# A change to a kernel

A Trainium2 kernel in raw Bass. Each change is traced through the code before it is run; then its result is given, and at the end why.

## The inputs

From the reference program:

~~~python
D_MODEL = 1024
BATCH = 1
SEQ = 256
DEPTH = 2
N_HEADS = 16
N_KV_HEADS = 4
HEAD_DIM = D_MODEL // N_HEADS
KV_GROUP = N_HEADS // N_KV_HEADS
QKV_DIM = (N_HEADS + 2 * N_KV_HEADS) * HEAD_DIM
SCALE = HEAD_DIM ** -0.5
GRID_W = 64
ROPE_THETA = 10000.0
ROPE_AXIS_DIM = HEAD_DIM // 2
Q_BLOCK = 128
WINDOW = 128
N_MIXERS = 2
N_REL_BUCKETS = 32
REL_MAX_DIST = 128
N_GROUPS = 4
EXPERTS_PER_GROUP = 4
N_EXPERTS = N_GROUPS * EXPERTS_PER_GROUP
TOP_K_IN_GROUP = 2
D_EXPERT = D_MODEL // 2
NORM_EPS = 1e-6
NEG_INF = -1e30
kernel_name = 'hybrid_axial_window_gqa_hier_moe_encoder'
_drawn_inputs = setup_inputs
def setup_inputs(seed: int = 0) -> dict:
    key = jax.random.key(seed)
    ks = jax.random.split(key, 16)
    f32 = jnp.float32
    nrm = lambda k, shape, scale: jax.random.normal(k, shape, f32) * scale
    return {
        'x': nrm(ks[0], (BATCH, SEQ, D_MODEL), 1.0),
        'ln_mix': 1.0 + nrm(ks[1], (DEPTH, D_MODEL), 0.02),
        'w_qkv': nrm(ks[2], (DEPTH, D_MODEL, QKV_DIM), D_MODEL ** -0.5),
        'q_norm': 1.0 + nrm(ks[3], (DEPTH, HEAD_DIM), 0.02),
        'k_norm': 1.0 + nrm(ks[4], (DEPTH, HEAD_DIM), 0.02),
        'w_o': nrm(ks[5], (DEPTH, N_HEADS * HEAD_DIM, D_MODEL), (N_HEADS * HEAD_DIM) ** -0.5),
        'rel_bias': nrm(ks[6], (N_HEADS, N_REL_BUCKETS), 0.5),
        'sinks': nrm(ks[7], (DEPTH // N_MIXERS, N_HEADS), 0.5),
        'ln_ffn': 1.0 + nrm(ks[8], (DEPTH, D_MODEL), 0.02),
        'w_group': nrm(ks[9], (DEPTH, D_MODEL, N_GROUPS), D_MODEL ** -0.5),
        'w_expert': nrm(ks[10], (DEPTH, D_MODEL, N_EXPERTS), D_MODEL ** -0.5),
        'w1': nrm(ks[11], (DEPTH, N_EXPERTS, D_MODEL, D_EXPERT), D_MODEL ** -0.5),
        'w3': nrm(ks[12], (DEPTH, N_EXPERTS, D_MODEL, D_EXPERT), D_MODEL ** -0.5),
        'w2': nrm(ks[13], (DEPTH, N_EXPERTS, D_EXPERT, D_MODEL), D_EXPERT ** -0.5),
    }
def setup_inputs(seed=0):
    import zlib
    import numpy as np
    out = dict(_drawn_inputs(seed))
    spreads = {}
    factors = {'ln_mix': 8.0, 'q_norm': 3.485, 'k_norm': 8.0, 'sinks': 8.0}
    for name, (base, spread) in spreads.items():
        noise = np.random.default_rng([zlib.crc32(name.encode()), seed]).standard_normal(out[name].shape)
        drawn = base * np.exp(spread * noise) if base else spread * noise
        out[name] = __import__('jax').numpy.asarray(drawn.astype(out[name].dtype))
    for name, factor in factors.items():
        out[name] = (out[name] * factor).astype(out[name].dtype)
    return out
~~~

## The kernel

This version passes the check below. Parts that the changes do not touch are left out, as marked.

~~~python
from contextlib import ExitStack
import concourse.bass as bass
import numpy as np
from concourse import mybir
F32 = mybir.dt.float32
I32 = mybir.dt.int32
ALU = mybir.AluOpType
ACT = mybir.ActivationFunctionType
AX = mybir.AxisListType.X
P = 128
D = 1024
SEQ = 256
TT = SEQ // P
KB = D // P
DEPTH = 2
HEADS, KV_HEADS, HD = 16, 4, 64
# ... lines 17 to 23 left out
GROUPS, PER_GROUP = 4, 4
EXPERTS = GROUPS * PER_GROUP
DE = 512
FB = DE // P
PAIRS = EXPERTS // 2
SLOTS = 64
ROUNDS = SEQ // SLOTS
UNIT = 4096
LOGITS = GROUPS + EXPERTS
REL = 2 * SEQ
STEPS = 2 * TT
SLICES = 2 * STEPS
DUOS = 2 * SLICES
def shape_constants():
    i = np.arange(P)
    ident = np.eye(P, dtype=np.float32)
    before = (i[:, None] < i[None, :]).astype(np.float32)
    slot = np.broadcast_to(np.arange(SLOTS, dtype=np.float32), (P, SLOTS))
    group = np.broadcast_to(np.arange(EXPERTS, dtype=np.float32) // PER_GROUP, (P, EXPERTS))
    half = HD // 4
# ... lines 44 to 60 left out
def encoder(nc, x, ln_mix, w_qkv, q_norm, k_norm, w_o, rel_bias, sinks, ln_ffn, w_group, w_expert,
            w1, w3, w2, table, spread, out):
    with ExitStack() as ctx:
        def sb(name, shape, dt=F32):
            return ctx.enter_context(nc.sbuf_tensor(name, shape, dt))
        def sem(name):
            return ctx.enter_context(nc.semaphore(name))
        x_sb = sb("x_sb", [P, TT, D])
        ring = sb("ring", [P, 6, UNIT])
        attw = sb("attw", [P, 5, UNIT])
# ... lines 71 to 73 left out
        ones = sb("ones", [P, P])
        ropet = sb("ropet", [P, 2, 2, TT, HD])
        wr = sb("wr", [P, KB, LOGITS])
        gqk = sb("gqk", [P, DEPTH, 2, HD])
        gains = sb("gains", [P, 2 * DEPTH, KB])
# ... lines 79 to 82 left out
        flag = sb("flag", [P, DEPTH], I32)
        ps = ctx.enter_context(nc.psum_tensor("ps", [P, 8, 512], F32))
        bias_dram = nc.dram_tensor("bias_rows", (HEADS, REL), F32, kind="Internal").ap()
        o = 0
        ident, o = consts[:, o:o + P], o + P
        flip, o = consts[:, o:o + P], o + P
        before, o = consts[:, o:o + P], o + P
        slot_no, o = consts[:, o:o + SLOTS], o + SLOTS
        group_no, o = consts[:, o:o + EXPERTS], o + EXPERTS
        rope_raw = consts[:, o:TABLE].rearrange("p (w t a s) -> p w t a s", w=2, t=TT, a=2)
        def ring_w13(which, e):
            return ring[:, 2 * which + e, :].rearrange("p (k f) -> p k f", k=KB)
        def ring_w2(e):
# ... lines 96 to 116 stand in the diff
        rel_rows = work[0:HEADS, 128:128 + BUCKETS]
        rel_t = posm[0:BUCKETS + 1, 0, :]
        xg = work[:, 0:1024].rearrange("p (k s) -> p k s", k=KB)
        y_sb = work[:, 1024:2048]
        h_sb = work[:, 2048:2560]
        hT = work[:, 2560:3072].rearrange("p (k s) -> p k s", k=FB)
# ... lines 123 to 125 left out
        rt = [work[:, 2048 + 64 * n:2112 + 64 * n] for n in range(14)]
# ... lines 127 to 130 left out
        mx, nb, sm, sd, se, rc, rs = (stat[:, 42 + 4 * n:46 + 4 * n].rearrange("p (b h) -> p b h", b=2) for n in range(7))
        x_landed = [sem(f"x_landed{tt}") for tt in range(TT)]
        table_landed, small_landed = sem("table_landed"), sem("small_landed")
        turn_landed, spread_landed, wr_landed = sem("turn_landed"), sem("spread_landed"), sem("wr_landed")
# ... lines 135 to 141 stand in the diff
        bias_made, bias_copied, rope_ready = sem("bias_made"), sem("bias_copied"), sem("rope_ready")
        squared, ms_ready, root_ready, rstd_ready = sem("squared"), sem("ms_ready"), sem("root_ready"), sem("rstd_ready")
        xt_done, xt_copied = sem("xt_done"), sem("xt_copied")
        qkv_done, sq_done, hms_ready, hroot_ready = sem("qkv_done"), sem("sq_done"), sem("hms_ready"), sem("hroot_ready")
        qkn_ready, turned, turn_copied = sem("qkn_ready"), sem("turned"), sem("turn_copied")
        scored, max_ready, exp_done, p_ready = sem("scored"), sem("max_ready"), sem("exp_done"), sem("p_ready")
        pt_done, pt_copied, pv_done, o_copied = sem("pt_done"), sem("pt_copied"), sem("pv_done"), sem("o_copied")
        wo_done, attn_added = sem("wo_done"), sem("attn_added")
        logits_done, exp_in, exp_out, sel_ready = sem("logits_done"), sem("exp_in"), sem("exp_out"), sem("sel_ready")
        pos_done, routed, flag_ready = sem("pos_done"), sem("routed"), sem("flag_ready")
        moe_out_dve, moe_out_act = sem("moe_out_dve"), sem("moe_out_act")
        dve_step, act_step = sem("dve_step"), sem("act_step")
        class MoeSems:
            def __init__(self, tag, credit):
# ... lines 156 to 161 left out
                self.w1_used = sem(tag + "w1_used")
                self.w3_used = sem(tag + "w3_used")
# ... lines 164 to 167 left out
                self.w2_used = sem(tag + "w2_used")
                self.y0_copied = sem(tag + "y0_copied")
                self.y1_copied = sem(tag + "y1_copied")
                self.scattered = sem(tag + "scattered")
                self.credit = credit
# ... lines 173 to 179 stand in the diff
        w2v = w2.rearrange("l e (k p) f -> l e p k f", p=P)
        def more_rounds(eng, L):
            eng.wait_ge(flag_ready, L + 1)
            return eng.value_load(flag[0:1, L:L + 1], min_val=0, max_val=1) > 0
        block = ctx.enter_context(nc.Block())
        @block.sync
        def _(sp):
            def load_wqkv(L, u):
                c = (NQ, 0, 512)[u]
                src = w_qkv[L].rearrange("(k p) f -> p k f", p=P)[:, :, c:c + 512]
                if u == 0:
                    for kh in range(2):
                        sp.dma_start(wqkv[u][:, 4 * kh:4 * kh + 4, :], src[:, 4 * kh:4 * kh + 4, :]).then_inc(wkv_landed[kh], 16)
                else:
                    sp.dma_start(wqkv[u], src).then_inc(wq_landed[u - 1], 16)
            def load_wo(L, a):
                wov = w_o[L].rearrange("(a c j d) f -> c d a j f", a=2, c=2, j=4)
                for c in range(2):
                    sp.dma_start(wo[HD * c:HD * c + HD, 4 * a:4 * a + 4, :], wov[c, :, a]).then_inc(wo_landed, 16)
            def load_unit(L, pair, u, landed, dst=None):
                view = (w1v, w3v, w2v)[u // 2]
# ... lines 201 to 215 stand in the diff
            sp.dma_start(rel_rows, rel_bias).then_inc(turn_landed, 16)
            sp.dma_start(x_sb[:, 1, :], xv[:, 1, :]).then_inc(x_landed[1], 16)
            load_wqkv(0, 0)
            load_wqkv(0, 1)
            sp.wait_ge(bias_copied, 1)
            sp.dma_start(bias_dram, bias_rows).then_inc(bias_written, 16)
# ... lines 222 to 259 stand in the diff
                            sp.wait_ge(extra[L].w2_used, r * (2 * PAIRS) + 2 * i + 1)
                            for u in range(6):
# ... lines 262 to 268 stand in the diff
                else:
                    sp.wait_ge(moe_out_act, 2 * DEPTH)
                sp.dma_start(out.rearrange("b (t p) d -> p (b t) d", p=P)[:, tt, :],
                             x_sb[:, tt, :]).then_inc(out_written, 16)
            sp.wait_ge(out_written, 16 * TT)
        @block.gpsimd
        def _(pool):
            def load_router(L):
                pool.dma_start(wr[:, :, 0:GROUPS], w_group[L].rearrange("(k p) g -> p k g", p=P)).then_inc(wr_landed, 16)
                pool.dma_start(wr[:, :, GROUPS:LOGITS], w_expert[L].rearrange("(k p) g -> p k g", p=P)).then_inc(wr_landed, 16)
            for L in range(DEPTH):
                for w, g in enumerate((q_norm, k_norm)):
                    pool.dma_start(gqk[:, L, w, :], g[L:L + 1, :].broadcast_to([P, HD])).then_inc(small_landed, 16)
# ... lines 282 to 286 left out
            pool.wait_ge(qkv_done, 6 * (DEPTH - 1) + 2)
            pool.wait_ge(qkn_ready, 6 * (DEPTH - 1))
            for u in range(DUOS):
                s, b = divmod(u, 4)
                tt, a = divmod(s, 2)
                c, jj = b % 2, b // 2
# ... lines 293 to 297 left out
                pool.dma_start(bias_sb[b], tile).then_inc(bias_landed[b], 16)
        @block.scalar
        def _(act):
# ... lines 301 to 319 left out
            for L in range(DEPTH):
                square_x(2 * L)
                if L == 0:
                    act.wait_ge(bias_made, 1)
                    act.copy(bias_rows, ps[0:HEADS, 3, 0:REL]).then_inc(bias_copied, 1)
                for g in range(6):
                    nh = KV_HEADS if g < 2 else 8
                    act.wait_ge(qkv_done, 6 * L + g + 1)
# ... lines 328 to 333 left out
                    act.activation(sq[:, 0:nh * HD], ps[:, g, 0:nh * HD], ACT.Square).then_inc(sq_done, 1)
                    act.wait_ge(hms_ready, 6 * L + g + 1)
                    act.activation(hr[:, 0:nh], hm[:, 0:nh], ACT.Sqrt).then_inc(hroot_ready, 1)
                    if g == 3:
                        act.wait_ge(turned, 5 * L + 1)
                        act.copy(kT.rearrange("p a t -> p (a t)"), ps[:, 6, :]).then_inc(turn_copied, 1)
                    if g == 4:
                        act.wait_ge(turned, 5 * L + 2)
                        act.copy(qT[:, 0, 0].rearrange("p j q -> p (j q)"), ps[:, 7, :]).then_inc(turn_copied, 1)
                for n, (a, tt) in enumerate(((0, 1), (1, 0), (1, 1))):
# ... lines 344 to 355 stand in the diff
                    if u >= 4:
                        act.wait_ge(pt_done, DUOS * L + u - 3)
                    for h in range(2):
                        src, scale = (ps[:, u % 4, 256 * h:256 * h + 256], SCALE) if L == 0 else (prob[:, u % 4, h, :], 1.0)
                        last = act.activation(prob[:, u % 4, h, :], src, ACT.Exp, bias=nb[:, u % 2, h:h + 1],
                                              scale=scale, accum_out=sm[:, u % 2, h:h + 1])
                    if L == 1:
                        last = act.activation(se[:, u % 2, :], sd[:, u % 2, :], ACT.Exp)
                    last.then_inc(exp_done, 1)
# ... lines 365 to 369 left out
                for n in range(2):
                    act.wait_ge(exp_in, 2 * L + n + 1)
                    if n == 0:
                        act.activation(rt[8][:, 0:TT * GROUPS], rt[8][:, 0:TT * GROUPS], ACT.Exp).then_inc(exp_out, 1)
                    else:
                        act.activation(rt[9][:, 0:TT], rt[9][:, 0:TT], ACT.Exp).then_inc(exp_out, 1)
                def moe_pair(m, R, i):
                    n = PAIRS * R + i
                    act.wait_ge(m.w1_used, n + 1)
                    act.activation(h_sb, ps[:, 6, :], ACT.Silu).then_inc(m.silu_done, 1)
                    act.wait_ge(m.ht_done, n + 1)
                    act.copy(hT.rearrange("p k s -> p (k s)"), ps[:, 6, :]).then_inc(m.ht_copied, 1)
                    act.wait_ge(m.pc_turned, n + 1)
                    act.copy(pcT.rearrange("p t c -> p (t c)"), ps[:, 5, 0:TT * P]).then_inc(m.pct_copied, 1)
                    act.wait_ge(m.w2_used, 2 * n + 2 + m.credit)
                    act.copy(y_sb[:, 512:1024], ps[:, 5, :]).then_inc(m.y1_copied, 1)
                with act.Fori(0, PAIRS) as i:
                    moe_pair(main, L, i)
                with act.If(more_rounds(act, L)):
# ... lines 389 to 391 left out
                    act.wait_ge(extra[L].scattered, (ROUNDS - 1) * PAIRS)
                act.wait_ge(main.scattered, PAIRS * (L + 1))
                for half in range(2):
                    act.copy(x_sb[:, 1, 512 * half:512 * half + 512], ps[:, 2 + half, :]).then_inc(moe_out_act, 1)
        @block.vector
        def _(dve):
            steps = [0]
            def step(ins):
                steps[0] += 1
                ins.then_inc(dve_step, 1)
                dve.wait_ge(dve_step, steps[0])
# ... lines 403 to 405 left out
            dve.tensor_copy(gains.rearrange("p n k -> p (n k)"), ps[:, 0, 0:2 * DEPTH * KB]).then_inc(gains_ready, 1)
            dve.tensor_copy(rel_t[0:BUCKETS, :], ps[0:BUCKETS, 0, 64:64 + HEADS]).then_inc(gains_ready, 1)
            dve.wait_ge(gains_ready, 2)
            def make_rotary_tables():
                dve.wait_ge(small_landed, SMALL)
                dve.wait_ge(table_landed, 16)
                for w in range(2):
                    g = gqk[:, 0, w, :].rearrange("p (a f s) -> p a f s", a=2, f=2)
                    for tt in range(TT):
                        for f in range(2):
                            dve.tensor_tensor(ropet[:, w, 0, tt, :].rearrange("p (a f s) -> p a f s", a=2, f=2)[:, :, f, :],
                                              g[:, :, f, :], rope_raw[:, 0, tt], ALU.mult)
                            ins = dve.scalar_tensor_tensor(
# ... lines 419 to 422 left out
            def mean_square(n):
                dve.wait_ge(squared, TT * (n + 1))
                dve.tensor_scalar(ms, ssq, 1.0 / D, EPS, ALU.mult, ALU.add).then_inc(ms_ready, 1)
# ... lines 426 to 429 left out
            def copy_xt(n, only=None):
                for tt in range(TT) if only is None else [only]:
                    for kh in range(2):
                        dve.wait_ge(xt_done, 4 * n + 2 * tt + kh + 1)
                        g = gains[:, n // 2 + DEPTH * (n % 2), 4 * kh:4 * kh + 4].unsqueeze(2).broadcast_to([P, 4, P])
                        dve.tensor_tensor(xT[:, 4 * kh:4 * kh + 4, P * tt:P * tt + P],
                                          ps[:, 4 + 2 * tt + kh, :].rearrange("p (k q) -> p k q", k=4), g,
                                          ALU.mult).then_inc(xt_copied, 1)
            def head_norm(L, g):
# ... lines 439 to 443 left out
                dve.tensor_scalar(hm[:, 0:nh], hs[:, 0:nh], ms_r2[:, tt:tt + 1], EPS, ALU.mult, ALU.add).then_inc(hms_ready, 1)
# ... lines 445 to 449 left out
                if part == 0:
                    dve.wait_ge(qkv_done, 6 * L + 2)
# ... lines 452 to 460 left out
                which = 0 if part else 1
                if L == 0:
# ... lines 463 to 466 left out
                    for f in range(2):
                        for a in range(2):
                            ins = dve.tensor_tensor(split(t2)[:, :, a, f, :], split(t0)[:, :, a, 1 - f, :],
                                                    Sf[:, a, f, :].unsqueeze(1).broadcast_to([P, nh, HD // 4]), ALU.mult)
                    step(ins)
                    dve.tensor_tensor(dst, shaped(t1), shaped(t2), ALU.add).then_inc(qkn_ready, 1)
                else:
                    gain = gqk[:, L, which, :]
                    if part:
                        for c in range(2):
                            ins = dve.tensor_tensor(dst[:, c], shaped(t0)[:, c], gain.unsqueeze(1).broadcast_to([P, 4, HD]), ALU.mult)
                    else:
                        ins = dve.tensor_tensor(dst, shaped(t0), gain.unsqueeze(1).broadcast_to([P, nh, HD]), ALU.mult)
                    ins.then_inc(qkn_ready, 1)
            def duo_max(L, u):
# ... lines 482 to 492 left out
                for h in range(2):
                    ins = dve.tensor_tensor_reduce(prob[:, b, h, :], bank[:, h, :], bias_sb[b][:, h, :], SCALE,
                                                   sink[:, h0 + h:h0 + h + 1], ALU.add, ALU.max, mx[:, u % 2, h:h + 1])
                step(ins)
                step(dve.tensor_tensor(sd[:, u % 2, :], sink[:, h0:h0 + 2], mx[:, u % 2, :], ALU.subtract))
                dve.tensor_scalar(nb[:, u % 2, :], mx[:, u % 2, :], -1.0, None, ALU.mult).then_inc(max_ready, 1)
            def duo_scale(L, u):
                dve.wait_ge(exp_done, DUOS * L + u + 1)
                total = sm[:, u % 2, :]
                if L == 1:
                    step(dve.tensor_tensor(rs[:, u % 2, :], total, se[:, u % 2, :], ALU.add))
                    total = rs[:, u % 2, :]
                step(dve.reciprocal(rc[:, u % 2, :], total))
# ... lines 506 to 509 left out
            def copy_o(L, s):
                tt, a = divmod(s, 2)
                dve.wait_ge(pv_done, SLICES * L + 2 * s + 2)
                dve.tensor_copy(oT[:, 4 * a:4 * a + 4, P * tt:P * tt + P],
                                ps[:, 6 + s % 2, :].rearrange("p (j q) -> p j q", j=4)).then_inc(o_copied, 1)
            E = EXPERTS
            by_tile = lambda n, w: rt[n][:, 0:TT * w].rearrange("p (t w) -> p t w", t=TT)
# ... lines 517 to 523 stand in the diff
                step(dve.memset(lg8, NEG))
                dve.wait_ge(logits_done, L + 1)
                logit = ps[:, 6, 0:TT * LOGITS].rearrange("p (t w) -> p t w", t=TT)
                dve.tensor_copy(lg8[:, :, 0:GROUPS], logit[:, :, 0:GROUPS])
                step(dve.tensor_copy(le, logit[:, :, GROUPS:LOGITS]))
                for vals, top, at in ((lg8, top_g, at_g), (lm, top_e, at_e)):
                    for tt in range(TT):
                        ins = dve.max(top[:, tt, :], vals[:, tt, :])
                    step(ins)
                    for tt in range(TT):
                        ins = dve.max_index(at[:, tt, :], top[:, tt, :], vals[:, tt, :])
                    step(ins)
                    if vals is lg8:
                        for tt in range(TT):
                            ins = dve.tensor_scalar(off[:, tt, :], group_no, at[:, tt, 0:1], NEG, ALU.not_equal, ALU.mult)
                        step(ins)
                        step(dve.tensor_tensor(lm, le, off, ALU.add))
                for tt in range(TT):
                    ins = dve.tensor_scalar(oh1[:, tt, :], slot_no[:, 0:E], at_e[:, tt, 0:1], None, ALU.is_equal)
                step(ins)
                for tt in range(TT):
                    ins = dve.scalar_tensor_tensor(sel[:, tt, :], slot_no[:, 0:E], at_e[:, tt, 1:2], oh1[:, tt, :],
                                                   ALU.is_equal, ALU.add)
                ins.then_inc(sel_ready, 1)
                dve.wait_ge(sel_ready, L + 1)
            def weigh_choice_in(L):
                dve.tensor_tensor(eg, lg8[:, :, 0:GROUPS], top_g[:, :, 0:1].broadcast_to([P, TT, GROUPS]), ALU.subtract)
                dve.tensor_tensor(e12.unsqueeze(2), top_e[:, :, 1:2], top_e[:, :, 0:1], ALU.subtract)
                step(dve.tensor_tensor(oh2, sel, oh1, ALU.subtract))
                step(dve.tensor_tensor(eg, eg, rstd.unsqueeze(2).broadcast_to([P, TT, GROUPS]), ALU.mult))
                dve.tensor_tensor(e12, e12, rstd, ALU.mult).then_inc(exp_in, 2)
                dve.wait_ge(exp_in, 2 * L + 2)
            def place(L):
                dve.wait_ge(pos_done, L + 1)
                step(dve.scalar_tensor_tensor(posm[:, :, 0:E], ps[:, 7, 0:TT * E].rearrange("p (t w) -> p t w", t=TT),
# ... lines 559 to 565 stand in the diff
                dve.wait_ge(exp_out, 2 * L + 2)
                dve.tensor_scalar(second_w, e12, 1.0, None, ALU.add)
                step(dve.tensor_reduce(sum_g, eg, AX, ALU.add))
                step(dve.tensor_tensor(sum_g, sum_g, second_w, ALU.mult))
                step(dve.reciprocal(first_w, sum_g))
                step(dve.tensor_tensor(second_w, first_w, e12, ALU.mult))
                dve.tensor_tensor(oh1, oh1, first_w.unsqueeze(2).broadcast_to([P, TT, E]), ALU.mult)
                step(dve.tensor_tensor(oh2, oh2, second_w.unsqueeze(2).broadcast_to([P, TT, E]), ALU.mult))
                step(dve.tensor_tensor(comb[:, :, :], oh1[:, :, :], oh2[:, :, :], ALU.add))
            def column(t, tt, n):
                return t[:, tt, n:n + 1] if isinstance(n, int) else t[:, tt, bass.ds(n, 1)]
            def build_gather(m, pair):
                for tt in range(TT):
                    for e in range(2):
                        ins = dve.tensor_scalar(pg[:, tt, e, :], slot_no, column(posm, tt, 2 * pair + e), rstd[:, tt:tt + 1],
                                                ALU.is_equal, ALU.mult)
                ins.then_inc(m.pg_built, 1)
            def build_combine(m, pair):
                for tt in range(TT):
                    for e in range(2):
                        ins = dve.tensor_scalar(pc[:, tt, e, :], slot_no, column(posm, tt, 2 * pair + e),
                                                column(comb, tt, 2 * pair + e), ALU.is_equal, ALU.mult)
                ins.then_inc(m.pc_built, 1)
            def copy_gathered(L, m, n, half):
                dve.wait_ge(m.gathered, 2 * n + half + 1)
# ... lines 591 to 593 left out
            def moe_pair(L, m, R, i, last=False):
                n = PAIRS * R + i
                if not last:
                    dve.wait_ge(m.gathered, 2 * n + 2)
                    build_gather(m, i + 1)
                build_combine(m, i)
                dve.wait_ge(m.silu_done, n + 1)
                dve.wait_ge(m.w3_used, n + 1)
                dve.tensor_tensor(h_sb, h_sb, ps[:, 7, :], ALU.mult).then_inc(m.h_ready, 1)
                if not last:
                    copy_gathered(L, m, n + 1, 0)
                dve.wait_ge(m.w2_used, 2 * n + 1 + m.credit)
                dve.tensor_copy(y_sb[:, 0:512], ps[:, 4, :]).then_inc(m.y0_copied, 1)
                if not last:
                    copy_gathered(L, m, n + 1, 1)
# ... lines 609 to 614 left out
            for L in range(DEPTH):
# ... lines 616 to 632 left out
                for n in range(4):
                    tt, half = divmod(n, 2)
                    dve.wait_ge(wo_done, 4 * L + n + 1)
                    xs = x_sb[:, tt, 512 * half:512 * half + 512]
                    dve.tensor_tensor(xs, xs, ps[:, n, :], ALU.add).then_inc(attn_added, 1)
# ... lines 638 to 647 left out
                dve.wait_ge(main.scattered, PAIRS * (L + 1))
                with dve.If(more_rounds(dve, L)):
                    m = extra[L]
                    with dve.Fori(0, ROUNDS - 1) as r:
                        dve.tensor_scalar(posm[:, :, :], posm[:, :, :], -float(SLOTS), None, ALU.add).then_inc(m.pg_built, 1)
                        dve.wait_ge(m.pg_built, (PAIRS + 1) * r + 1)
                        build_gather(m, 0)
                        moe_round(L, m, r)
                        dve.wait_ge(m.scattered, PAIRS * r + PAIRS)
                for half in range(2):
                    dve.tensor_copy(x_sb[:, 0, 512 * half:512 * half + 512], ps[:, half, :]).then_inc(moe_out_dve, 1)
        @block.tensor
        def _(pe):
            def turn_x(n, only=None):
                for tt in range(TT) if only is None else [only]:
# ... lines 663 to 670 left out
                    for kh in range(2):
                        for k in range(4):
                            c = (4 * kh + k) * P
                            last = pe.transpose(ps[:, 4 + 2 * tt + kh, P * k:P * k + P], x_sb[:, tt, c:c + P], ident)
                        last.then_inc(xt_done, 1)
# ... lines 676 to 679 left out
            pe.transpose(ps[0:BUCKETS, 0, 64:64 + HEADS], rel_rows, ident[0:HEADS, 0:HEADS]).then_inc(gains_turned, 1)
            for L in range(DEPTH):
# ... lines 682 to 688 left out
                for g in range(6):
                    part, tt = divmod(g, 2)
                    pe.wait_ge(xt_copied, 8 * L + 2 * tt + 2)
                    if g in (4, 5):
                        pe.wait_ge(xt_copied, 8 * L + 4)
# ... lines 694 to 697 left out
                    for k in range(KB):
                        if part == 0 and k % 4 == 0:
                            pe.wait_ge(wkv_landed[k // 4], 16 * (L + 1))
                        last = pe.matmul(ps[:, g, :], xT[:, k, P * tt:P * tt + P], wqkv[part][:, k, :],
                                         start=(k == 0), stop=(k == KB - 1))
                    last.then_inc(qkv_done, 1)
                    if g == 3:
                        pe.wait_ge(xt_copied, 8 * L + 4)
                        pe.wait_ge(qkn_ready, 6 * L + 2)
                        for a in range(2):
                            for t in range(TT):
                                last = pe.transpose(ps[:, 6, 256 * a + P * t:256 * a + P * t + P],
                                                    kn[:, t, P * a:P * a + P], ident)
                        last.then_inc(turned, 1)
                    if g == 4:
                        pe.wait_ge(qkn_ready, 6 * L + 3)
                        for j in range(4):
                            last = pe.transpose(ps[:, 7, P * j:P * j + P], qn[:, 0, P * j:P * j + P], order)
                        last.then_inc(turned, 1)
                def turn_q(n):
                    pe.wait_ge(qkn_ready, 6 * L + 3 + n)
                    pe.wait_ge(turn_copied, 5 * L + n)
                    for j in range(4):
                        last = pe.transpose(ps[:, 7 - n % 2, P * j:P * j + P], qn[:, n % 2, P * j:P * j + P], order)
                    last.then_inc(turned, 1)
                def scores(v):
                    tt, a, jj = v // 4, v // 2 % 2, v % 2
# ... lines 725 to 731 left out
                    for h in range(2):
                        for c in range(2):
                            last = pe.matmul(ps[:, 2 * jj + c, 256 * h:256 * h + 256],
                                             qT[HD * c:HD * c + HD, a, tt, 2 * jj + h, :],
                                             kT[HD * c:HD * c + HD, a, :], start=True, stop=True,
                                             tile_position=(HD * c, 0))
                            if h:
                                last.then_inc(scored, 1)
                def turn_probs(u):
# ... lines 741 to 743 left out
                    for t in range(TT):
                        for h in range(2):
                            q0 = 256 * t + P * h
                            last = pe.transpose(ps[:, 4 + u % 2, q0:q0 + P], prob[:, u % 4, h, P * t:P * t + P], order)
                    last.then_inc(pt_done, 1)
                def weigh(v):
                    s, jj = divmod(v, 2)
                    a = s % 2
                    pe.wait_ge(pt_copied, DUOS * L + 2 * v + 2)
                    if s >= 2:
                        pe.wait_ge(o_copied, STEPS * L + s - 1)
                    for t in range(TT):
# ... lines 756 to 762 stand in the diff
                    tt, half = divmod(n, 2)
                    for b in range(KB):
                        last = pe.matmul(ps[:, n, :], oT[:, b, P * tt:P * tt + P], wo[:, b, 512 * half:512 * half + 512],
                                         start=(b == 0), stop=(b == KB - 1))
                    last.then_inc(wo_done, 1)
# ... lines 768 to 772 left out
                for v in range(SLICES):
                    turn_probs(2 * v)
                    turn_probs(2 * v + 1)
                    if v + 2 < SLICES:
# ... lines 777 to 783 left out
                weigh(SLICES - 1)
                project(1)
                pe.wait_ge(o_copied, STEPS * (L + 1))
                for n in range(2, 4):
                    project(n)
# ... lines 789 to 812 stand in the diff
                        for tt in range(TT):
                            last = pe.matmul(ps[:, 7 - half, P * k:P * k + P], x_sb[:, tt, c:c + P],
                                             pg[:, tt].rearrange("p e s -> p (e s)"), start=(tt == 0), stop=(tt == TT - 1))
                    last.then_inc(m.gathered, 1)
                def scatter(m, n):
                    pe.wait_ge(m.y0_copied, n)
                    pe.wait_ge(m.y1_copied, n)
                    for tt in range(TT):
                        for half in range(2):
                            last = pe.matmul(ps[:, 2 * tt + half, :], pcT[:, tt, :], y_sb[:, 512 * half:512 * half + 512],
                                             start=False, stop=False, skip_group_check=True)
                    last.then_inc(m.scattered, 1)
                def moe_pair(m, R, i, built, landed, w13=ring_w13, w2=ring_w2, first=False, last_pair=False):
                    n = PAIRS * R + i
                    pe.wait_ge(m.xg_copied, 2 * n + 2)
                    for which, used in ((0, m.w1_used), (1, m.w3_used)):
                        landed(2 * which)
                        landed(2 * which + 1)
                        for k in range(KB):
                            for e in range(2):
                                last = pe.matmul(ps[SLOTS * e:SLOTS * e + SLOTS, 6 + which, :],
                                                 xg[:, k, SLOTS * e:SLOTS * e + SLOTS], w13(which, e)[:, k, :],
                                                 start=(k == 0), stop=(k == KB - 1), tile_position=(0, SLOTS * e))
                        last.then_inc(used, 1)
                    if not first:
                        scatter(m, n)
                    pe.wait_ge(m.h_ready, n + 1)
                    for k in range(FB):
                        last = pe.transpose(ps[:, 6, P * k:P * k + P], h_sb[:, P * k:P * k + P], ident)
                    last.then_inc(m.ht_done, 1)
                    if not last_pair:
                        pe.wait_ge(m.pg_built, built + 1)
                        gather(m, 0)
                    pe.wait_ge(m.pc_built, n + 1)
                    for tt in range(TT):
                        last = pe.transpose(ps[:, 5, P * tt:P * tt + P], pc[:, tt].rearrange("p e s -> p (e s)"), ident)
                    last.then_inc(m.pc_turned, 1)
                    pe.wait_ge(m.ht_copied, n + 1)
                    landed(4)
                    landed(5)
                    for half in range(2):
                        for k in range(FB):
                            for e in range(2):
                                last = pe.matmul(ps[SLOTS * e:SLOTS * e + SLOTS, 4 + half, :],
                                                 hT[:, k, SLOTS * e:SLOTS * e + SLOTS],
                                                 w2(e)[:, k, 512 * half:512 * half + 512],
                                                 start=(k == 0), stop=(k == FB - 1), tile_position=(0, SLOTS * e))
                        last.then_inc(m.w2_used, 1)
                        if half == 0:
                            if not last_pair:
                                gather(m, 1)
                            pe.wait_ge(m.pct_copied, n + 1)
                pe.wait_ge(main.pg_built, PAIRS * L + 1)
# ... lines 866 to 890 stand in the diff
                    pe.transpose(ps[:, 7, 0:P], ident, ident).then_inc(m.w2_used, 1)
                    with pe.Fori(0, ROUNDS - 1) as r:
                        has = lambda i: (lambda u: pe.wait_ge(extra_landed[L], 96 * PAIRS * r + 96 * i + 96))
                        b0 = (PAIRS + 1) * r + 1
                        pe.wait_ge(m.pg_built, b0 + 1)
                        gather(m, 0)
                        gather(m, 1)
                        moe_pair(m, r, 0, b0 + 1, has(0), first=True)
                        with pe.Fori(1, PAIRS - 1) as i:
                            moe_pair(m, r, i, b0 + i + 1, has(i))
                        moe_pair(m, r, PAIRS - 1, b0 + PAIRS, has(PAIRS - 1), last_pair=True)
                        scatter(m, PAIRS * r + PAIRS)
_INS = ["x", "ln_mix", "w_qkv", "q_norm", "k_norm", "w_o", "rel_bias", "sinks", "ln_ffn", "w_group", "w_expert",
        "w1", "w3", "w2"]
def kernel(**inputs):
# ... lines 906 to 910 left out
    for name, a in [(n, np.ascontiguousarray(inputs[n])) for n in _INS] + [("table", table), ("spread", spread)]:
        arrays[f"in_{name}_dram"] = a
        args.append(nc.dram_tensor(f"in_{name}_dram", a.shape, mybir.dt.from_np(a.dtype), kind="ExternalInput").ap())
# ... lines 914 to 917 left out
~~~

## The check

Each version is built for the chip and then run in the instruction-level simulator with its race detector on. The run must end, and the outputs must be finite and agree with the reference within bounds. A version can fail by a data race, a semaphore race, a deadlock, NaN or inf, wrong values, a read of memory that it has not written, or a refusal by the build. The simulator fills memory that was never written with NaN and refuses most reads of bytes that still belong to an earlier tile.

## Change 1, to the kernel above

~~~diff
--- before.py
+++ after.py
@@ -96,21 +96,23 @@
             return ring[:, 4 + e, :].rearrange("p (k f) -> p k f", k=FB)
         wqkv = [attw[:, u, :].rearrange("p (k f) -> p k f", k=KB) for u in range(3)]
         wo = attw[:, 3:5, :].rearrange("p u f -> p (u f)").rearrange("p (b f) -> p b f", b=KB)
-        pair1_w13 = [[attw[:, 2 * which + e, :].rearrange("p (k f) -> p k f", k=KB) for e in range(2)] for which in range(2)]
-        pair1_w2 = [attw[:, 4, :].rearrange("p (k f) -> p k f", k=FB), ring_w2(1)]
-        kn = attw[:, 0, 0:512].rearrange("p (t c) -> p t c", t=TT)
-        vv = attw[:, 0, 512:1024].rearrange("p (t c) -> p t c", t=TT)
-        kT = attw[:, 0, 1024:1536].rearrange("p (a t) -> p a t", a=2)
-        qn = attw[:, 0, 1536:2560].rearrange("p (b c) -> p b c", b=2)
+        def odd_w13(which, e):
+            return attw[:, 2 * which + e, :].rearrange("p (k f) -> p k f", k=KB)
+        def odd_w2(e):
+            return ring_w2(1) if e else attw[:, 4, :].rearrange("p (k f) -> p k f", k=FB)
+        vv = attw[:, 0, 0:512].rearrange("p (t c) -> p t c", t=TT)
+        kT = attw[:, 0, 512:1024].rearrange("p (a t) -> p a t", a=2)
+        qn = attw[:, 0, 1024:2048].rearrange("p (b c) -> p b c", b=2)
+        kn = attw[:, 0, 2048:2560].rearrange("p (t c) -> p t c", t=TT)
+        pT = [attw[:, 0, o:o + 1024].rearrange("p (c t q) -> p c t q", c=2, t=TT) for o in (2048, 1024)]
         qT = attw[:, 1, 0:2048].rearrange("p (a t j q) -> p a t j q", a=2, t=TT, j=4)
         prob = attw[:, 1, 2048:4096].rearrange("p (b h k) -> p b h k", b=4, h=2)
-        pT = attw[:, 2, :].rearrange("p (b c t q) -> p b c t q", b=2, c=2, t=TT)
         xT = work[:, 0:2048].rearrange("p (k t) -> p k t", k=KB)
         oT = work[:, 0:2048].rearrange("p (b t) -> p b t", b=KB)
         t0, t1, t2, sq = (work[:, 2048 + 512 * n:2560 + 512 * n] for n in range(4))
         square_dump = work[:, 2048:3072]
-        bias_sb = [attw[:, 0, 2560 + 512 * b:3072 + 512 * b].rearrange("p (h k) -> p h k", h=2) for b in range(3)]
-        bias_sb.append(ropet.rearrange("p w c t d -> p (w c t d)").rearrange("p (h k) -> p h k", h=2))
+        bias_sb = [room.rearrange("p (h k) -> p h k", h=2) for room in
+                   (attw[:, 0, 3072:3584], attw[:, 0, 3584:4096], ropet.rearrange("p w c t d -> p (w c t d)"), t2)]
         bias_rows = work[0:HEADS, 3072:3584]
         spread_sb = work[0:BUCKETS + 1, 3584:4096]
         gain_rows = work[0:2 * DEPTH * KB, 0:128]
@@ -135,7 +137,9 @@
         wkv_landed = [sem(f"wkv_landed{kh}") for kh in range(2)]
         wq_landed = [sem(f"wq_landed{a}") for a in range(2)]
         wo_landed = sem("wo_landed")
-        ring_landed = [sem(f"ring_landed{u}") for u in range(6)]
+        even_landed = [sem(f"even_landed{u}") for u in range(5)]
+        odd_landed = [sem(f"odd_landed{u}") for u in range(5)]
+        last_landed = sem("last_landed")
         bias_written, out_written = sem("bias_written"), sem("out_written")
         bias_landed = [sem(f"bias_landed{b}") for b in range(4)]
         consts_set, gains_turned, gains_ready = sem("consts_set"), sem("gains_turned"), sem("gains_ready")
@@ -173,7 +177,6 @@
         main = MoeSems("m_", 0)
         extra = [MoeSems(f"x{L}_", 1) for L in range(DEPTH)]
         extra_landed = [sem(f"extra_landed{L}") for L in range(DEPTH)]
-        pair1_landed = [sem(f"pair1_landed{u}") for u in range(5)]
         SMALL = 16 * 5
         w1v = w1.rearrange("l e (k p) f -> l e p k f", p=P)
         w3v = w3.rearrange("l e (k p) f -> l e p k f", p=P)
@@ -201,15 +204,21 @@
                 if dst is None:
                     dst = ring_w2(u % 2) if u >= 4 else ring_w13(u // 2, u % 2)
                 sp.dma_start(dst, view[L, 2 * pair + u % 2]).then_inc(landed, 16)
-            def load_when_free(L, pair, done):
-                for u in range(6):
-                    if u == 0:
-                        sp.wait_ge(main.w1_used, done)
-                    if u == 2:
-                        sp.wait_ge(main.w3_used, done)
-                    if u == 4:
-                        sp.wait_ge(main.w2_used, 2 * done)
-                    load_unit(L, pair, u, ring_landed[u])
+            def load_even(L, pair, us):
+                for u in us:
+                    load_unit(L, pair, u, even_landed[u])
+            def load_odd(L, pair, us):
+                for u in us:
+                    load_unit(L, pair, u, odd_landed[u], odd_w2(0) if u == 4 else odd_w13(u // 2, u % 2))
+            def load_over(L, i, load_pair):
+                n = PAIRS * L + i + 1
+                sp.wait_ge(main.w1_used, n)
+                load_pair(L, i + 2, (0, 1))
+                sp.wait_ge(main.w3_used, n)
+                load_pair(L, i + 2, (2, 3))
+                sp.wait_ge(main.w2_used, 2 * n)
+                load_unit(L, i + 1, 5, last_landed)
+                load_pair(L, i + 2, (4,))
             xv = x.rearrange("b (t p) d -> p (b t) d", p=P)
             sp.dma_start(x_sb[:, 0, :], xv[:, 0, :]).then_inc(x_landed[0], 16)
             sp.dma_start(gain_rows[0:DEPTH * KB, :], ln_mix.rearrange("l (k p) -> (l k) p", p=P)).then_inc(turn_landed, 16)
@@ -222,38 +231,30 @@
             load_wqkv(0, 2)
             for a in range(2):
                 load_wo(0, a)
-            for u in range(6):
-                load_unit(0, 0, u, ring_landed[u])
+            load_even(0, 0, range(5))
+            load_unit(0, 0, 5, last_landed)
             for L in range(DEPTH):
-                n = PAIRS * L
+                n = PAIRS * (L + 1)
+                sp.wait_ge(qkv_done, 6 * (L + 1))
+                load_odd(L, 1, (2,))
                 sp.wait_ge(pv_done, SLICES * (L + 1))
-                for u in range(3):
-                    load_unit(L, 1, u, pair1_landed[u], pair1_w13[u // 2][u % 2])
+                load_odd(L, 1, (0, 1))
                 sp.wait_ge(wo_done, 4 * (L + 1))
-                load_unit(L, 1, 3, pair1_landed[3], pair1_w13[1][1])
-                load_unit(L, 1, 4, pair1_landed[4], pair1_w2[0])
-                sp.wait_ge(main.w1_used, n + 1)
-                load_unit(L, 2, 0, ring_landed[0])
-                load_unit(L, 2, 1, ring_landed[1])
-                sp.wait_ge(main.w3_used, n + 1)
-                load_unit(L, 2, 2, ring_landed[2])
-                load_unit(L, 2, 3, ring_landed[3])
-                sp.wait_ge(main.w2_used, 2 * (n + 1))
-                load_unit(L, 1, 5, ring_landed[5])
-                load_unit(L, 2, 4, ring_landed[4])
+                load_odd(L, 1, (3, 4))
+                with sp.Fori(0, PAIRS // 2 - 1) as j:
+                    load_over(L, 2 * j, load_even)
+                    load_over(L, 2 * j + 1, load_odd)
+                sp.wait_ge(main.w2_used, 2 * (n - 1))
+                load_unit(L, PAIRS - 1, 5, last_landed)
                 if L + 1 < DEPTH:
-                    sp.wait_ge(main.w1_used, n + 2)
+                    sp.wait_ge(main.w1_used, n)
                     load_wqkv(L + 1, 0)
                     load_wqkv(L + 1, 1)
-                    sp.wait_ge(main.w3_used, n + 2)
+                    sp.wait_ge(main.w3_used, n)
                     load_wqkv(L + 1, 2)
                     load_wo(L + 1, 0)
-                sp.wait_ge(main.w2_used, 2 * (n + 2))
-                load_unit(L, 2, 5, ring_landed[5])
-                if L + 1 < DEPTH:
+                    sp.wait_ge(main.w2_used, 2 * n)
                     load_wo(L + 1, 1)
-                with sp.Fori(3, PAIRS) as i:
-                    load_when_free(L, i, n + i)
                 with sp.If(more_rounds(sp, L)):
                     with sp.Fori(0, ROUNDS - 1) as r:
                         with sp.Fori(0, PAIRS) as i:
@@ -262,7 +263,8 @@
                                 load_unit(L, i, u, extra_landed[L])
                     sp.wait_ge(extra[L].scattered, (ROUNDS - 1) * PAIRS)
                 if L + 1 < DEPTH:
-                    load_when_free(L + 1, 0, n + PAIRS)
+                    load_even(L + 1, 0, range(5))
+                    load_unit(L + 1, 0, 5, last_landed)
             for tt in range(TT):
                 if tt == 0:
                     sp.wait_ge(moe_out_dve, 2 * DEPTH)
@@ -344,12 +346,11 @@
                     act.wait_ge(turned, 5 * L + 3 + n)
                     act.copy(qT[:, a, tt].rearrange("p j q -> p (j q)"), ps[:, 6 + n % 2, :]).then_inc(turn_copied, 1)
                 def copy_probs(u):
-                    s, b = divmod(u, 4)
-                    c, jj = b % 2, b // 2
+                    v, c = divmod(u, 2)
                     act.wait_ge(pt_done, DUOS * L + u + 1)
-                    if s >= 2:
-                        act.wait_ge(pv_done, SLICES * L + u // 2 - 3)
-                    act.copy(pT[:, s % 2, c, :, 256 * jj:256 * jj + 256],
+                    if v >= 2:
+                        act.wait_ge(pv_done, SLICES * L + v - 1)
+                    act.copy(pT[v % 2][:, c],
                              ps[:, 4 + u % 2, :].rearrange("p (t q) -> p t q", t=TT)).then_inc(pt_copied, 1)
                 for u in range(DUOS):
                     act.wait_ge(max_ready, DUOS * L + u + 1)
@@ -517,7 +518,7 @@
             lg8, top_g, le, off, lm, top_e = (by_tile(0, 8), by_tile(1, 8), by_tile(2, E), by_tile(3, E), by_tile(4, E),
                                               by_tile(5, 8))
             oh1, sel, eg, e12 = by_tile(6, E), by_tile(7, E), by_tile(8, GROUPS), rt[9][:, 0:TT]
-            oh2, sum_g, first_w, second_w, raw = by_tile(10, E), rt[11][:, 0:TT], rt[12][:, 0:TT], rt[12][:, 8:8 + TT], by_tile(13, E)
+            oh2, sum_g, first_w, second_w, oh_sum = by_tile(10, E), rt[11][:, 0:TT], rt[12][:, 0:TT], rt[12][:, 8:8 + TT], rt[13][:, 0:E]
             at_g = top_at[:, 0:8 * TT].rearrange("p (t w) -> p t w", t=TT)
             at_e = top_at[:, 8 * TT:16 * TT].rearrange("p (t w) -> p t w", t=TT)
             def choose(L):
@@ -559,7 +560,8 @@
                                               1.0, sel, ALU.add, ALU.mult))
                 step(dve.tensor_scalar(posm[:, :, 0:E], posm[:, :, 0:E], -1.0, None, ALU.add))
                 build_gather(main, 0)
-                step(dve.tensor_reduce(sum_g[:, 0:1], ps[:, 7, TT * E:TT * E + E], AX, ALU.max))
+                step(dve.tensor_reduce(oh_sum, ps[:, 7, 2 * E:4 * E].rearrange("p (t w) -> p w t", t=TT), AX, ALU.add))
+                step(dve.tensor_reduce(sum_g[:, 0:1], oh_sum, AX, ALU.max))
                 dve.tensor_scalar(flag[:, L:L + 1], sum_g[:, 0:1], float(SLOTS), None, ALU.is_gt).then_inc(flag_ready, 1)
                 dve.wait_ge(flag_ready, L + 1)
             def weigh_choice(L):
@@ -756,7 +758,7 @@
                         for c in range(2):
                             kv = HD * (2 * a + c)
                             last = pe.matmul(ps[HD * c:HD * c + HD, 6 + s % 2, 256 * jj:256 * jj + 256],
-                                             vv[:, t, kv:kv + HD], pT[:, s % 2, c, t, 256 * jj:256 * jj + 256],
+                                             vv[:, t, kv:kv + HD], pT[v % 2][:, c, t, :],
                                              start=(t == 0), stop=(t == TT - 1), tile_position=(0, HD * c))
                     last.then_inc(pv_done, 1)
                 def project(n):
@@ -789,24 +791,25 @@
                     if n == 2:
                         turn_x(2 * L + 1, 0)
                 turn_x(2 * L + 1, 1)
-                for n in range(4):
-                    tt, half = divmod(n, 2)
-                    pe.matmul(ps[:, n, :], ident, x_sb[:, tt, 512 * half:512 * half + 512], start=True, stop=True)
-                pe.wait_ge(xt_copied, 8 * L + 8)
+                def seed(tt):
+                    for half in range(2):
+                        pe.matmul(ps[:, 2 * tt + half, :], ident, x_sb[:, tt, 512 * half:512 * half + 512], start=True, stop=True)
+                seed(0)
                 pe.wait_ge(wr_landed, 32 * (L + 1))
                 for tt in range(TT):
+                    pe.wait_ge(xt_copied, 8 * L + 6 + 2 * tt)
                     for k in range(KB):
                         last = pe.matmul(ps[:, 6, LOGITS * tt:LOGITS * tt + LOGITS], xT[:, k, P * tt:P * tt + P], wr[:, k, :],
                                          start=(k == 0), stop=(k == KB - 1))
                 last.then_inc(logits_done, 1)
+                seed(1)
                 pe.wait_ge(sel_ready, L + 1)
                 sel = rt[7][:, 0:TT * EXPERTS].rearrange("p (t w) -> p t w", t=TT)
                 E = EXPERTS
-                pe.matmul(ps[:, 7, 0:E], before, sel[:, 0, :], start=True, stop=True)
-                pe.matmul(ps[:, 7, E:2 * E], ones[:, :], sel[:, 0, :], start=True, stop=False)
-                pe.matmul(ps[:, 7, E:2 * E], before, sel[:, 1, :], start=False, stop=True)
-                pe.matmul(ps[:, 7, 2 * E:3 * E], ones[:, :], sel[:, 0, :], start=True, stop=False)
-                pe.matmul(ps[:, 7, 2 * E:3 * E], ones[:, :], sel[:, 1, :], start=False, stop=True).then_inc(pos_done, 1)
+                sel_row = sel.rearrange("p t w -> p (t w)")
+                pe.matmul(ps[:, 7, 0:2 * E], before, sel_row, start=True, stop=False)
+                pe.matmul(ps[:, 7, E:2 * E], ones[:, :], sel[:, 0, :], start=False, stop=True)
+                pe.matmul(ps[:, 7, 2 * E:4 * E], ones[:, :], sel_row, start=True, stop=True).then_inc(pos_done, 1)
                 def gather(m, half):
                     for k in range(4):
                         c = (4 * half + k) * P
@@ -866,25 +869,18 @@
                 pe.wait_ge(flag_ready, L + 1)
                 gather(main, 0)
                 gather(main, 1)
-                def ring_has(i):
-                    def landed(u):
-                        before_it = (PAIRS - 1) * L + (L if u == 5 else 0)
-                        skipped = 0 if isinstance(i, int) and i == 0 else 1
-                        if u == 5:
-                            skipped = 0
-                        pe.wait_ge(ring_landed[u], 16 * (before_it + 1 - skipped) + 16 * i)
-                    return landed
-                def pair1_has(u):
-                    if u < 5:
-                        pe.wait_ge(pair1_landed[u], 16 * (L + 1))
-                    else:
-                        pe.wait_ge(ring_landed[5], 16 * (PAIRS * L + 2))
                 b0 = PAIRS * L
-                moe_pair(main, L, 0, b0 + 1, ring_has(0), first=True)
-                moe_pair(main, L, 1, b0 + 2, pair1_has, lambda which, e: pair1_w13[which][e], lambda e: pair1_w2[e])
-                with pe.Fori(2, PAIRS - 1) as i:
-                    moe_pair(main, L, i, i + (b0 + 1), ring_has(i))
-                moe_pair(main, L, PAIRS - 1, b0 + PAIRS, ring_has(PAIRS - 1), last_pair=True)
+                def even_has(i, half_i):
+                    return lambda u: pe.wait_ge(*((even_landed[u], 16 * half_i + 16 * (PAIRS // 2 * L + 1)) if u < 5 else
+                                                  (last_landed, 16 * i + 16 * (b0 + 1))))
+                def odd_has(i, half_i):
+                    return lambda u: pe.wait_ge(*((odd_landed[u], 16 * half_i + 16 * (PAIRS // 2 * L + 1)) if u < 5 else
+                                                  (last_landed, 16 * i + 16 * (b0 + 1))))
+                moe_pair(main, L, 0, b0 + 1, even_has(0, 0), first=True)
+                with pe.Fori(0, PAIRS // 2 - 1) as j:
+                    moe_pair(main, L, 2 * j + 1, 2 * j + (b0 + 2), odd_has(2 * j + 1, j), odd_w13, odd_w2)
+                    moe_pair(main, L, 2 * j + 2, 2 * j + (b0 + 3), even_has(2 * j + 2, j + 1))
+                moe_pair(main, L, PAIRS - 1, b0 + PAIRS, odd_has(PAIRS - 1, PAIRS // 2 - 1), odd_w13, odd_w2, last_pair=True)
                 scatter(main, PAIRS * (L + 1))
                 with pe.If(more_rounds(pe, L)):
                     m = extra[L]
~~~

### Trace

1. The hunks in order.
   - Views: the pair-1 lists become `odd_w13`/`odd_w2`. In `attw[:, 0]`, vv, kT, qn, kn and two `pT` buffers are laid out anew. `bias_sb` moves to 3072:4096, `ropet` and `t2`.
   - Semaphores: `ring_landed` and `pair1_landed` give way to `even_landed`, `odd_landed` and `last_landed`.
   - SP: the loads alternate between ring and attw.
   - ACT: `copy_probs` double-buffers by v.
   - DVE: `raw` becomes `oh_sum`, and the flag reduction changes.
   - PE `weigh`: reads `pT[v % 2]`.
   - PE router: the seed is split, the `xt_copied` wait moves inside the tt loop, and the position matmuls are merged in bank 7.
   - PE experts: odd and even pairs alternate in a Fori.

2. Layout of `attw[:, 0]`: vv 0:512, kT 512:1024, qn 1024:2048, kn 2048:2560, pT[0] 2048:3072, pT[1] 1024:2048, bias 3072:3584 and 3584:4096. Only pT overlaps others. Does pT[1] overwrite qn before PE turns it? ACT's n loop waits `turned` up to 5L+5 before its first `copy_probs`, and that count covers every qn and kn transpose. Both overlaps are closed by that wait.

3. `bias_sb[3]` is now t2, work columns 3072:3584. The pool queue waits `qkv_done` 8 and `qkn_ready` 6. The printed use of t2 is in the `L == 0` branch, whose last addition precedes `qkn_ready` 6. `bias_rows` shares the bytes but belongs to layer 0. The layer-1 branch prints only t0. Lines 452 to 460 and 293 to 297 are left out; nothing printed conflicts.

4. pT reuse. u=0,1 give v=0; u=4 gives v=2 and waits `pv_done` 8L+1, which is weigh(0), the last reader of pT[0]. u=15 gives v=7 and waits 8L+6, weigh(5). The indices match: c is u%2 both ways, and `pT[v % 2][:, c, t, :]` is 256 wide. Could PE and ACT block each other? Slice v needs weigh(v-2), while its own weigh stands after its turn_probs, with one weigh left over after the loop. Part of that PE loop is left out, but the visible lag of one fits without a cycle.

5. SP loads before the experts. Unit 2 of pair 1 goes to attw 2 after `qkv_done` 6(L+1), when wqkv[2] is finished and pT no longer lives there. Units 0 and 1 go to attw 0 and 1 after `pv_done` 8(L+1). Units 3 and 4 go to attw 3 and 4 after `wo_done` 4(L+1). Each destination's last reader is covered.

6. The Fori runs j=0..2. For L=0, j=0: `load_over(0, 0, load_even)` waits w1_used 1 and w3_used 1, then w2_used 2, and loads pair 2 plus unit 5 of pair 1. The odd call waits for 2, 2 and 4, then loads pair 3 plus unit 5 of pair 2. j=2 loads pairs 6 and 7 and unit 5 of pairs 5 and 6. Unit 5 of pair 7 follows w2_used 14. Next-layer weights wait for w1_used 8, w3_used 8 and w2_used 16, matching pair 7's use of attw 0-1, 2-3 and 4.

7. Landed counts: even pairs 0, 2, 4, 6 need 16, 32, 48, 64 in layer 0, and pair 0 of layer 1 needs 80. `16 * half_i + 16 * (4L + 1)` yields these. Odd pairs give the same. `last_landed` needs 16(8L+i+1). Each new load waits for its slot's consumer, so one transfer is in flight per semaphore, which meets the Trainium skill's DMA page on sharing semaphores. `built` is 2j+b0+2 for pair 2j+1 and 2j+b0+3 for pair 2j+2, equal to the old i+b0+1.

8. Bank 7 positions: columns 0:2E take `before @ sel` with start, and E:2E then adds `ones @ sel0`, the same sum as before. The later start at 2E:4E clears bits but not data, and nothing accumulates afterwards. Columns 2E:4E hold per-tile totals. The view "p w t" is summed over t into 16 values, then maximised: the same test of total count against 64. One PSUM input per DVE instruction is legal. Whether the check objects to 0:E never receiving stop is not shown.

9. Router start on PE. `turn_x(2 * L + 1, 1)` transposes into `ps[:, 4 + 2 * tt + kh, ...]`, so tt=1 fills banks 6 and 7. Then `seed(0)` writes banks 0 and 1, whose old contents were read before `attn_added`, which x's first tile depends on. seed(1) uses banks 2 and 3.

10. The moved wait: `pe.wait_ge(xt_copied, 8 * L + 6 + 2 * tt)`. With n=2L+1, `copy_xt` starts from 8L+4. Tile 0, banks 4 and 5, brings 8L+5 and 8L+6; tile 1 reads bank 6 for 8L+7 and bank 7 for 8L+8. For tt=0 in layer 0 the wait is 6. That proves xT's tile-0 columns are written, so the operand is safe. Is the output safe too?

11. The output is `ps[:, 6, LOGITS * tt:LOGITS * tt + LOGITS]`: bank 6, columns 0:20. At count 6 DVE has not necessarily read bank 6; its read of `ps[:, 4 + 2 * tt + kh, :]` with tt=1, kh=0 is what raises the count to 7. The removed line waited for 8L+8 before any logits matmul. Does something else order them? `seed(0)` waits for nothing, and `wr_landed` comes from the pool queue's DMA. PE's in-order stream orders its own transposes before the logits, but not DVE's read. `sel_ready` comes later.

12. So the tt=0 matmuls write bank 6, all partitions, while DVE's `tensor_tensor` reading all of bank 6 is unordered with them. The bytes at columns 0:20 overlap as well. The Trainium skill's PSUM page says a TensorE write with a VectorE access to one bank and quadrant must be guarded by semaphore, since the hardware does not arbitrate. If the write came first, xT block 0 of tile 1 would also be corrupted. The missing edge holds in both layers, the first time at `xt_copied` 6.

13. Weighing: weight rotation, pT and counters close on printed waits. The open question in step 8 is weaker than the missing order in step 11, which is absent on every schedule. The forecast is a race report on PSUM bank 6 between the tile-0 logits matmul and DVE's copy of the tile-1 transposes; wrong values would only be its consequence.

Verdict before the run: it fails with a data race (chance of passing: 5 in 100).

### Result

The version failed with a data race.

~~~text
PsumBankConflict: PSUM bank conflict (core 0): PE WRITE(ps) and the earlier DVE READ(ps) both use PSUM bank 6, partitions 0-31, and nothing orders them: the earlier instruction is DVE instruction #187 and engine PE is only synchronized with DVE instructions through #185.
Prior Instruction I-1257 : DVE TensorTensor wait:S[xt_done]>=7 out=[dt.float32@work_set+128:[[4096, 128], [256, 4], [1, 128]]] in=[dt.float32@ps_set+3072:[[4096, 128], [1, 512]], dt.float32@gains_set+16:[[32, 128], [1, 4], [0, 128]]] op=AluOpType.mult  update:S[xt_copied]++1
Current Instruction I-2686 :  PE Matmult wait:S[xt_copied]>=6 out=[dt.float32@ps_set+3072:[[4096, 128], [1, 20]]] in=[dt.float32@wr_set:[[160, 128], [1, 20]], dt.float32@work_set:[[4096, 128], [1, 128]]] start_tensor_calc=True stop_tensor_calc=False tile_size=(128, 128) tile_position=(0, 0) 
~~~

## Trying a fix

Step 11 found it. The Matmult's output [1, 20] at ps_set+3072 is the tile-0 logits in bank 6, waiting `xt_copied` >= 6; the TensorTensor waiting `xt_done` >= 7 is DVE's kh=0 copy of tile 1, which that count leaves out.

~~~diff
--- before.py
+++ after.py
@@ -798,5 +798,5 @@
                 pe.wait_ge(wr_landed, 32 * (L + 1))
                 for tt in range(TT):
-                    pe.wait_ge(xt_copied, 8 * L + 6 + 2 * tt)
+                    pe.wait_ge(xt_copied, 8 * L + 7 + tt)
                     for k in range(KB):
                         last = pe.matmul(ps[:, 6, LOGITS * tt:LOGITS * tt + LOGITS], xT[:, k, P * tt:P * tt + P], wr[:, k, :],
~~~

Tile 0 now waits for 8L+7, raised by the copy that reads bank 6, and tile 1 for 8L+8, which completes xT. The last copy reads bank 7, so tile 0 may still overlap it. PE's own transposes need no logits, so no cycle arises. The risk left is the merged position matmuls in bank 7, where columns 0:E never receive a stop; a group check hidden by this race could object. Chance of passing: 84 in 100.

The patched version passed the check.

The patched version passed; it was not run on a chip. The patch cures the fault: the tile-0 matmuls now wait for the read of their own bank, 6. It gives up their overlap with that one copy but keeps the one with the copy out of bank 7, so the split wait survives. The run also accepts the merged position matmuls, whose columns 0:E get no stop.

## Why change 1 failed

The rule comes from the message and from the Trainium skill's PSUM page: accesses of two engines to one bank and quadrant need a semaphore between them. Before the change, `pe.wait_ge(xt_copied, 8 * L + 8)` stood before all logits matmuls and covered the reads of all four banks. By that page a chip is exposed too: accesses that overlap in time raise `PSUM_COLLISION` and can return wrong data (not run).

The trace in hindsight. The forecast was right. Steps 10 to 12 decided it: step 10 separated the operand, safe at 6, from the output, and step 11 tied the read of bank 6 to the count of 7. Step 3 rested partly on left-out lines, as it said. Step 4's lack of a cycle and step 9's order before `seed(0)` also lean on left-out lines. The patched version differs from the failing one only in the router's `xt_copied` wait and passes, so in the simulator the pT, bias and weight-ring changes and the matmul without stop on columns 0:E, left open in step 8, are accepted together.

To carry over. When a wait for a whole group of copies is split into per-tile waits, check the count against the output's PSUM bank as well as the operand: the other engine's last access to that bank, in the quadrants written, must be counted at the lower value or be ordered by another edge.
